# A change to a kernel

A Trainium2 kernel in raw Bass. Each change is traced through the code before it is run; then its result is given, and at the end why.

## The inputs

From the reference program:

~~~python
D_MODEL = 1024
BATCH = 1
SEQ = 512
DEPTH = 2
CHUNK = 64
Q_BLOCK = 128
N_MIXERS = 2
ATTN_HEADS = 8
ATTN_HEAD_DIM = 64
ATTN_WIDTH = ATTN_HEADS * 2 * ATTN_HEAD_DIM
ROPE_DIM = ATTN_HEAD_DIM // 4
ROPE_THETA = 500000.0
CONV_WIDTH = 3
CONV_CH = D_MODEL
D_FF = -(-8 * D_MODEL // (3 * 256)) * 256
ALPHA = (2 * DEPTH) ** 0.25
BETA = (8 * DEPTH) ** -0.25
N_ATTN_LAYERS = (DEPTH + 1) // 2
N_CONV_LAYERS = DEPTH // 2
LN_EPS = 1e-5
NEG_INF = -1e30
DEPTH_2 = 1
N_HEADS_ATTN = 8
N_KV_HEADS = 2
HEAD_DIM_ATTN = 64
ATTN_GROUP = N_HEADS_ATTN // N_KV_HEADS
WINDOW = 128
ATTN_BLOCK = WINDOW
N_REL_BUCKETS = 32
REL_MAX_DISTANCE = 128
N_HEADS_MLSTM = 4
HEAD_DIM_MLSTM = 128
MLSTM_CHUNK = 64
CONV_WIDTH_2 = 5
ATTN_Q_W = N_HEADS_ATTN * HEAD_DIM_ATTN
ATTN_KV_W = N_KV_HEADS * HEAD_DIM_ATTN
MLSTM_W = N_HEADS_MLSTM * HEAD_DIM_MLSTM
MLSTM_GATE_W = 2 * 2 * N_HEADS_MLSTM
MERGE_W = 2 * D_MODEL
D_IN_PROJ = sum(IN_SPLITS)
N_GROUPS = 4
EXPERTS_PER_GROUP = 8
TOP_K_EXPERT = 2
def setup_inputs(seed=0):
    out = dict(first_inputs(seed))
    for name, value in second_inputs(seed + 1).items():
        if name != "x":
            out[name + "_2"] = value
    return out
def setup_inputs(seed=0):
    import zlib
    import numpy as np
    out = dict(_drawn_inputs(seed))
    spreads = {}
    factors = {'attn_lambda_q2': 5.712,
     'attn_subln_g': 2.909,
     'norm1_g_2': 3.376,
     'attn_q_gain_2': 6.664,
     'attn_k_gain_2': 7.375,
     'attn_sink_2': 8.0,
     'mlstm_conv_b_2': 18.733,
     'mlstm_out_gain_2': 4.933,
     'merge_b_2': 7.072,
     'norm2_g_2': 2.704,
     'b_router_group_2': 3.343,
     'b_router_expert_2': 3.149}
    for name, (base, spread) in spreads.items():
        noise = np.random.default_rng([zlib.crc32(name.encode()), seed]).standard_normal(out[name].shape)
        drawn = base * np.exp(spread * noise) if base else spread * noise
        out[name] = __import__('jax').numpy.asarray(drawn.astype(out[name].dtype))
    for name, factor in factors.items():
        out[name] = (out[name] * factor).astype(out[name].dtype)
    return out
~~~

## The kernel

This version passes the check below. Parts that the changes do not touch are left out, as marked.

~~~python
import math
from contextlib import ExitStack, contextmanager
import numpy as np
import concourse.bass as bass
from concourse import mybir
F32 = mybir.dt.float32
F32R = mybir.dt.float32r
I32 = mybir.dt.int32
U32 = mybir.dt.uint32
ALU = mybir.AluOpType
ACT = mybir.ActivationFunctionType
AX_X = mybir.AxisListType.X
P = 128
SEQ = 512
TILES = SEQ // P
D = 1024
DC = D // P
BANKF = 512
# ... lines 19 to 23 left out
D_FF = 2816
FC = D_FF // P
ALPHA = 4.0 ** 0.25
LN_EPS = 1e-5
RMS_EPS = 1e-6
# ... lines 29 to 34 left out
BUCKETS = 32
# ... lines 36 to 56 left out
RING = 4
# ... lines 58 to 63 stand in the diff
        counts = (2, 2, 1, 2, 1) if n == 5 else (2, 2, 2, 2)
# ... lines 65 to 71 left out
class Count:
    def __init__(self, sem):
        self.sem, self.start, self.n, self.first = sem, 0, 0, 0
    def add(self, k=1):
        self.n += k
        return self.now
    @property
    def now(self):
        return self.start + self.n
    def mod(self, m):
        return (self.first + self.n) % m
# ... lines 83 to 86 left out
    first = {c: c.now for c in per}
# ... lines 88 to 94 left out
        c.start, c.n, c.first = first[c] + n * k, 0, first[c] + n * k
# ... lines 96 to 102 left out
def build(nc, A, out):
    ctx = ExitStack()
    with ctx:
        base = (nc.sbuf_base + 63) // 64 * 64
        at = [base]
        def place(name, shape, dt, where=at):
            size = int(np.prod(shape[1:])) * 4
            t = nc.alloc_sbuf_tensor_at(name, shape, dt, offset=where[0])
            where[0] += (size + 31) // 32 * 32
            return t
        def sem(name):
            return ctx.enter_context(nc.semaphore(name))
        wraw = place("wraw", [P, RING, 2, BANKF], F32)
        whi = place("whi", [P, RING, 2, BANKF], F32R)
        wlo = place("wlo", [P, RING, 2, BANKF], F32R)
# ... lines 118 to 129 stand in the diff
        arena = at[0]
        aa = [arena]
        qkT = place("qkT", [P, 16, SEQ], F32, aa)
        vtok = place("vtok", [P, TILES, D], F32, aa)
        qk = place("qk", [P, 2, TILES, BANKF], F32, aa)
# ... lines 135 to 140 stand in the diff
        lams = place("lams", [P, 8], F32, aa)
        osq = place("osq", [P, P], F32, aa)
        oss = place("oss", [P, U1], F32, aa)
        orstd = place("orstd", [P, U1], F32, aa)
        rl = place("rl", [P, U1, 2], F32, aa)
        ratio = place("ratio", [P, 2], F32, aa)
        gsub = place("gsub", [P, 2], F32, aa)
# ... lines 148 to 158 stand in the diff
        v2 = place("v2", [P, TILES, KVW], F32, ad)
# ... lines 160 to 162 left out
        tail = ad[0]
# ... lines 164 to 188 left out
        uhi = place("uhi", [P, DC, SEQ], F32R, au)
        ulo = place("ulo", [P, DC, SEQ], F32R, au)
# ... lines 191 to 235 left out
        before = gb[:, 1, 384:512]
# ... lines 237 to 239 left out
        g3 = place("g3", [P, D], F32, [af[0]])
# ... lines 241 to 244 left out
        x2d = nc.dram_tensor("x2d", [SEQ, D], F32, kind="Internal").ap()
        ps = ctx.enter_context(nc.psum_tensor("ps", [P, 8, BANKF], F32))
        w_loaded = [sem(f"w_loaded{s}") for s in range(RING)]
        w_hi = sem("w_hi")
        w_lo = sem("w_lo")
        w_used = sem("w_used")
        acc_free = sem("acc_free")
        tile_full = sem("tile_full")
        ms_ready = sem("ms_ready")
        sd_ready = sem("sd_ready")
        xn_ready = sem("xn_ready")
        xt_full = sem("xt_full")
        xt_hi = sem("xt_hi")
        xt_lo = sem("xt_lo")
        const_in = sem("const_in")
        x_in = sem("x_in")
        gb_in = sem("gb_in")
        dve_step = sem("dve_step")
        act_step = sem("act_step")
        lam_prod = sem("lam_prod")
        lam_exp = sem("lam_exp")
        rope_done = sem("rope_done")
# ... lines 267 to 281 left out
        ol_ready = sem("ol_ready")
        side_ready = sem("side_ready")
        k_hi = sem("k_hi")
        k_lo = sem("k_lo")
# ... lines 286 to 340 left out
        u_lo = sem("u_lo")
        x2_stored = [sem(f"x2_stored{n}") for n in range(2)]
# ... lines 343 to 376 left out
        wo = A["attn_w_o"][0].rearrange("(k p) n -> p k n", p=P)
        block = ctx.enter_context(nc.Block())
        @block.sync
        def _(sp):
# ... lines 381 to 388 left out
            def load(parts):
                j = pair[0]
                slot_free(j)
                for dst, src in parts(j % RING):
                    sp.dma_start(dst, src).then_inc(w_loaded[j % RING], 16)
                pair[0] += 1
            def moe_loads(sp):
                wx = A["l_expert"]
                sp.wait_ge(w_used, pair[0])
                def load_experts(ea, eb, i=None):
                    for s in range(SLOTS):
                        if i is not None:
                            sp.wait_ge(m_used, i * SLOTS + (s + 1))
                        src = wx[bass.ds(eb if s % 2 else ea, 1), s // 2, :, :].rearrange("e p n -> p (e n)")
# ... lines 403 to 409 stand in the diff
                def expert(n):
                    return sp.value_load(be[0:1, bass.ds(n, 1)], min_val=0, max_val=EXPERTS - 1)
                with sp.Fori(0, more) as i:
                    load_experts(expert(i * 2 + 2), expert(i * 2 + 3), i)
                sp.wait_ge(y_stored, more * 16 + 32)
                for t in range(TILES):
# ... lines 416 to 432 stand in the diff
                    for u in range(RING):
                        s = (j0 + u) % RING
                        sp.wait_ge(w_hi, g * RING + (j0 + u - RING + 1))
                        sp.wait_ge(w_lo, g * RING + (j0 + u - RING + 1))
# ... lines 437 to 439 left out
            def ffn_stream(layer):
                wg = A["ffn_w_gate"][layer].rearrange("(k p) n -> p k n", p=P)
                wu = A["ffn_w_up"][layer].rearrange("(k p) n -> p k n", p=P)
                wd = A["ffn_w_down"][layer].rearrange("(k p) n -> p k n", p=P)
# ... lines 444 to 455 stand in the diff
                for k in range(0, chunks, 2):
# ... lines 457 to 463 stand in the diff
            block_stream(w2, COL_K, 2 * KVW)
# ... lines 465 to 470 left out
            wbm = A["w_branch_mlstm_2"][0].rearrange("(k p) n -> p k n", p=P)
# ... lines 472 to 478 stand in the diff
        def _(act):
            loads = [Count(w_loaded[s]) for s in range(RING)]
            hi, step = Count(w_hi), Count(act_step)
# ... lines 482 to 521 stand in the diff
            act.dma_start(sinx[:, :, :, :], A["c_sin"]).then_inc(const_in, 16)
            for n, name in enumerate(("q1", "k1", "q2", "k2")):
                act.dma_start(lamv[:, n, :], A[f"attn_lambda_{name}"][0].partition_broadcast(P)).then_inc(const_in, 16)
            act.dma_start(gsub[:, 0:1], A["attn_subln_g"][0].rearrange("(e a) -> e a", a=1)).then_inc(const_in, 16)
            act.dma_start(gb[:, 0, :], A["ln1_g"][0].partition_broadcast(P)).then_inc(gb_in, 16)
# ... lines 527 to 538 left out
            act.wait_ge(lam_prod, 1)
# ... lines 540 to 545 stand in the diff
                    nk = (u // HEADS + 1) * P
# ... lines 547 to 549 left out
                    for c in range(2):
                        act.activation(prob[:, u % 2, c, 0:nk], ps[:, 2 * (u % 2) + c, 0:nk], ACT.Exp,
                                       bias=nmax[:, u % 2, c:c + 1],
# ... lines 553 to 560 left out
                if k >= 4:
# ... lines 562 to 564 left out
                    if u:
# ... lines 566 to 571 stand in the diff
                act.wait_ge(on_turned, b + 1)
# ... lines 573 to 580 stand in the diff
            free.add(6)
            def next_norm(g, b):
                act.dma_start(gb[:, 0, :], g.partition_broadcast(P)).then_inc(gb_in, 16)
                if b is not None:
                    act.dma_start(gb[:, 1, :], b.partition_broadcast(P)).then_inc(gb_in, 16)
            def product_groups(n, dmas, cols, take, keep, next_split):
                per = {c: RING for c in (hi, used)} | {c: 1 for c in (free, kh, side)}
                per |= {c: 16 * dmas for c in loads}
                def body(g, following):
# ... lines 590 to 596 left out
                    act.wait_ge(acc_free, free.add())
                    keep(g).then_inc(k_hi, 1)
# ... lines 599 to 617 stand in the diff
            product_groups(
# ... lines 619 to 632 stand in the diff
            act.dma_start(cut[:, :, :], A["c_cut"]).then_inc(vec_in, 16)
            n2s = Count(n2_sd)
            def root2(cols):
                act.wait_ge(n2_ms, n2s.now + 1)
# ... lines 637 to 724 left out
            for half in range(2):
                for _ in range(RING):
                    split()
                act.wait_ge(u_sum, half + 1)
                act.copy(uhi[:, 4 * half:4 * half + 4, :], mgs[:, 4 * half:4 * half + 4, :]).then_inc(u_hi, 1)
            for _ in range(RING):
                split()
# ... lines 732 to 738 stand in the diff
            more = act.value_load(be[0:1, UNITS:UNITS + 1], min_val=EXPERTS // 2 - 1, max_val=PAIRS - 1)
            def keep_tokens(n):
                act.wait_ge(xg_turned, n + 1)
                act.copy(mx[:, :, :].rearrange("p (b c) n -> p b (c n)", b=2), ps[:, 4:6, :]).then_inc(mx_ready, 1)
# ... lines 743 to 753 left out
# ... lines 754 to 779 stand in the diff
# ... lines 780 to 782 left out
            pool.tensor_tensor(gwlo[:, :, :, 0:4], g4, gwhi[:, :, :, 0:4].bitcast(F32), ALU.subtract).then_inc(gw_split, 1)
# ... lines 784 to 836 left out
        def _(dve):
            step = Count(dve_step)
            used, free, tfull = Count(w_used), Count(acc_free), Count(tile_full)
            ms, xn, xtlo = Count(ms_ready), Count(xn_ready), Count(xt_lo)
            gbs = Count(gb_in)
            def run(ins, count=step):
                ins.then_inc(count.sem, 1)
# ... lines 844 to 881 stand in the diff
# ... lines 882 to 958 left out
            def o_low(b):
                dve.wait_ge(oh_ready, b + 1)
                hiv = xhi[:, :, b * P:(b + 1) * P].rearrange("p (b c) n -> p b c n", b=2)
                lov = xlo[:, :, b * P:(b + 1) * P].rearrange("p (b c) n -> p b c n", b=2)
# ... lines 963 to 969 left out
# ... lines 970 to 976 stand in the diff
                    par = free.mod(2)
                    dve.wait_ge(w_used, used.add(RING))
# ... lines 979 to 981 left out
# ... lines 982 to 988 stand in the diff
                                                     ps[:, 4 * par + 2:4 * par + 4, :].rearrange("p b n -> p (b n)"), ALU.mult),
# ... lines 990 to 996 stand in the diff
            per_step = {step: 4}
# ... lines 998 to 1005 left out
            product_groups(
# ... lines 1007 to 1030 stand in the diff
            def head_norm(v, s, n, cols):
# ... lines 1032 to 1179 left out
            for half in range(2):
                ga_, gm_ = mgs[:, 4 * half:4 * half + 4, :], mgs[:, 8 + 4 * half:12 + 4 * half, :]
                for g in (ga_, gm_):
                    par = free.mod(2)
                    dve.wait_ge(w_used, used.add(2))
                    run(dve.tensor_tensor(g, g, ps[:, 4 * par:4 * par + 4, :], ALU.mult), free)
# ... lines 1186 to 1204 stand in the diff
            tok4 = lambda v, n: v.unsqueeze(1).to_broadcast([P, TILES, n])
# ... lines 1206 to 1317 left out
        def _(pe):
            pair = Count(w_used)
            xt = Count(xt_full)
            free, klo, xlow, xnr = Count(acc_free), Count(k_lo), Count(xt_lo), Count(xn_ready)
            def pair_ready(ahead=0):
                pe.wait_ge(w_lo, pair.now + 1 + ahead)
            def three(dst, ahi, alo, bhi, blo, start, stop):
                pe.matmul(dst, ahi, bhi, start=start, stop=False)
                pe.matmul(dst, ahi, blo, start=False, stop=False)
                return pe.matmul(dst, alo, bhi, start=False, stop=stop)
# ... lines 1328 to 1339 stand in the diff
                        for t in range(TILES):
                            tok = slice(t * P, (t + 1) * P)
# ... lines 1342 to 1345 left out
            def feature_group(banks, chunks=DC, first=0):
                par = free.mod(2)
                if free.first + free.n >= 2:
# ... lines 1349 to 1354 stand in the diff
                        for b in range(banks):
                            f = slice(b * P, (b + 1) * P)
                            mm = three(ps[:, 4 * par + b, :], whi[:, s, c, f], wlo[:, s, c, f],
                                       xhi[:, first + k, :], xlo[:, first + k, :], k == 0, k == chunks - 1)
# ... lines 1359 to 1402 stand in the diff
                               rows[0:BUCKETS + 1, 1, :], start=True, stop=True)
# ... lines 1404 to 1406 left out
            pe.wait_ge(const_in, 16 * 8)
# ... lines 1408 to 1414 stand in the diff
                token_group()
# ... lines 1416 to 1460 left out
            for b in range(TILES):
                pe.wait_ge(on_ready, b + 1)
# ... lines 1463 to 1479 stand in the diff
                token_group(cols)
# ... lines 1481 to 1610 left out
            pe.wait_ge(ym_lo, 1)
# ... lines 1612 to 1621 stand in the diff
                for k in range(DC):
# ... lines 1623 to 1696 left out
    half, exact = BUCKETS // 2, BUCKETS // 4
# ... lines 1698 to 1724 left out
        np.repeat(a.astype(np.float32).reshape(TILES, P, 1, HALF), 8, axis=2).transpose(1, 0, 2, 3))
# ... lines 1726 to 1741 left out
        for kind in range(2):
# ... lines 1743 to 1763 left out
    A = {name: nc.dram_tensor(name, a.shape, mybir.dt.from_np(a.dtype), kind="ExternalInput").ap()
         for name, a in arrays.items()}
# ... lines 1766 to 1769 left out
~~~

## The check

Each version is built for the chip and then run in the instruction-level simulator with its race detector on. The run must end, and the outputs must be finite and agree with the reference within bounds. A version can fail by a data race, a semaphore race, a deadlock, NaN or inf, wrong values, a read of memory that it has not written, or a refusal by the build. The simulator fills memory that was never written with NaN and refuses most reads of bytes that still belong to an earlier tile. The race detector takes semaphore waits and drains, with what follows from them, as order. Queue order serves between TensorE's matmuls and transposes, except in the row-tile case below; on another engine it does not order a compute instruction's write after an earlier compute instruction's read, whatever the distance. It also counts as data races, when nothing orders them, two engines on one PSUM bank and 32-partition quadrant, reads included; two matmuls from different row tiles of one tiling mode into one bank and quadrant; and two Pool instructions in which different Q7 cores both read or both write the same 16 partitions, the cores being counted from each operand's start partition. A wait on an engine's compute instruction covers its earlier compute instructions. Most reads of SBUF or PSUM bytes last written under another tensor's name are refused, padding included.

## Change 1, to the kernel above

~~~diff
--- before.py
+++ after.py
@@ -58,6 +58,7 @@
 U1 = TILES * HEADS
 PARTS = (5, 4, 5, 4, 5, 4, 5)
 KM, VM, OM, MG = 0, 1, 2, 3
+CONV_ORDER = (2, 3, 0, 1)
 def schedule():
     steps = []
     for g, n in enumerate(PARTS):
@@ -118,12 +119,14 @@
         xhi = place("xhi", [P, DC, SEQ], F32R)
         xlo = place("xlo", [P, DC, SEQ], F32R)
         hres = place("hres", [P, TILES, D], F32)
+        at_scr = at[0]
         scr = place("scr", [P, 2, D], F32)
         gb = place("gb", [P, 2, D], F32)
         ident = place("ident", [P, P], F32)
         stats = place("stats", [P, TILES, 2, 6], F32)
         mv = place("mv", [P, TILES, 2], F32)
         rstd = place("rstd", [P, TILES], F32)
+        epsc = place("epsc", [P, 2], F32)
         nmax = place("nmax", [P, 2, 2], F32)
         lsum = place("lsum", [P, 2, 2], F32)
         rsum = place("rsum", [P, 2, 2], F32)
@@ -135,6 +138,7 @@
         prob = place("prob", [P, 2, 2, SEQ], F32, aa)
         attn = place("attn", [P, 2, SEQ], F32, aa)
         attnT = place("attnT", [P, 2, SEQ], F32, aa)
+        at_cos = aa[0]
         cosx = place("cosx", [P, TILES, 8, HALF], F32, aa)
         sinx = place("sinx", [P, TILES, 8, HALF], F32, aa)
         lamv = place("lamv", [P, 4, DH], F32, aa)
@@ -148,11 +152,18 @@
         af = [arena]
         hhi = place("hhi", [P, FC, SEQ], F32R, af)
         hlo = place("hlo", [P, FC, SEQ], F32R, af)
+        down_hi = [hhi[:, 2 * i:2 * i + 2, :] for i in range(RING)]
+        down_lo = [hlo[:, 2 * i:2 * i + 2, :] for i in range(RING)]
+        wo_at = (at_scr, at_cos, arena, arena + 8192)
+        wo_hi = [place(f"wo_hi{i}", [P, 2, BANKF], F32R, [wo_at[i]])[:, :, :] for i in range(RING)]
+        wo_lo = [place(f"wo_lo{i}", [P, 2, BANKF], F32R, [wo_at[i] + 4096])[:, :, :] for i in range(RING)]
         ac = [arena]
         yhi = place("yhi", [P, DC, SEQ], F32R, ac)
         ylo = place("ylo", [P, DC, SEQ], F32R, ac)
         upad = place("upad", [P, 2 + SEQ], F32, ac)
         cw = place("cw", [P, 3, DC], F32, ac)
+        cout_hi = [place(f"cout_hi{i}", [P, 2, BANKF], F32R, ac)[:, :, :] for i in range(RING)]
+        cout_lo = [place(f"cout_lo{i}", [P, 2, BANKF], F32R, ac)[:, :, :] for i in range(RING)]
         ad = [arena]
         q2T = place("q2T", [P, HEADS // 2, SEQ], F32, ad)
         k2T = place("k2T", [P, KVH, SEQ], F32, ad)
@@ -403,7 +414,7 @@
                         sp.dma_start(wexp[s][:, :], src).then_inc(m_loaded[s], 16)
                 load_experts(0, 1)
                 for t in range(TILES):
-                    sp.wait_ge(xn_ready, 16 + t + 1)
+                    sp.wait_ge(xn_ready, 32 + 2 * (t + 1))
                     sp.dma_start(x2d[t * P:(t + 1) * P, :], scr[:, t % 2, :]).then_inc(x2_stored[t % 2], 16)
                 sp.wait_ge(routed, 1)
                 more = sp.value_load(be[0:1, UNITS:UNITS + 1], min_val=EXPERTS // 2 - 1, max_val=PAIRS - 1)
@@ -416,17 +427,18 @@
                     for k in range(TOP):
                         sp.dma_start(wexp[2 * t + k][:, 0:D], y2d[k * SEQ + t * P:k * SEQ + (t + 1) * P, :]).then_inc(y_in[t], 16)
                 for t in range(TILES):
-                    sp.wait_ge(xn_ready, 20 + t + 1)
+                    sp.wait_ge(xn_ready, 40 + t + 1)
                     sp.dma_start(out[0, t * P:(t + 1) * P, :], hres[:, t, :]).then_inc(out_done, 16)
                 sp.wait_ge(out_done, 16 * TILES)
-            def rows_stream(w, chunks):
-                for k in range(0, chunks, 2):
-                    for half in range(2):
-                        load(lambda s: [(wraw[:, s, :, :], w[:, k:k + 2, half * BANKF:(half + 1) * BANKF])])
+            def rows_stream(w, chunks, tail, halves):
+                steps = [(k, half) for k in range(0, chunks - tail, 2) for half in range(2)]
+                steps += [(k, half) for half in halves for k in range(chunks - tail, chunks, 2)]
+                for k, half in steps:
+                    load(lambda s: [(wraw[:, s, :, :], w[:, k:k + 2, half * BANKF:(half + 1) * BANKF])])
             for g in range(6):
                 for k in range(0, DC, 2):
                     load(lambda s: [(wraw[:, s, :, :], wq[:, k:k + 2, g * BANKF:(g + 1) * BANKF])])
-            rows_stream(wo, DC)
+            rows_stream(wo, DC, DC, (0, 1))
             def looped(n, parts):
                 j0 = pair[0]
                 with sp.Fori(0, n) as g:
@@ -444,12 +456,12 @@
                 H = BANKF // 2
                 looped(FC // 2, lambda g, u, s: [(wraw[:, s, :, part * H:(part + 1) * H], w[:, 2 * u:2 * u + 2, bass.ds(g * H, H)])
                                                  for part, w in enumerate((wg, wu))])
-                rows_stream(wd, FC)
+                rows_stream(wd, FC, 2 * RING, (1, 0))
             ffn_stream(0)
             wc = A["conv_w_in"][0].rearrange("(k p) (three n) -> p k three n", p=P, three=3)
             looped(DC, lambda g, u, s: [(wraw[:, s, :, part * P:(part + 1) * P], wc[:, 2 * u:2 * u + 2, part, bass.ds(g * P, P)])
                                         for part in range(3)])
-            rows_stream(A["conv_w_out"][0].rearrange("(k p) n -> p k n", p=P), DC)
+            rows_stream(A["conv_w_out"][0].rearrange("(k p) n -> p k n", p=P), DC, DC, (1, 0))
             ffn_stream(1)
             w2 = A["w_in_2"][0].rearrange("(k p) n -> p k n", p=P)
             def block_stream(w, c0, cols, chunks=DC):
@@ -457,7 +469,7 @@
                     load(lambda s: [(wraw[:, s, :, 0:cols], w[:, k:k + 2, c0:c0 + cols])])
             block_stream(w2, COL_Q, QW)
             sp.wait_ge(rel_stored, 16)
-            sp.wait_ge(xn_ready, 16)
+            sp.wait_ge(xn_ready, 32)
             for h in range(HEADS):
                 src = relrows[h, P - 1:P - 1 + P * (NREL - 1)].rearrange("(q c) -> q c", c=NREL - 1)[:, 0:3 * P]
                 sp.dma_start(relb[:, h, :], src).then_inc(relb_in, 16)
@@ -472,7 +484,7 @@
             for half in range(2):
                 block_stream(wba, half * BANKF, BANKF, 4)
                 block_stream(wbm, half * BANKF, BANKF, 4)
-            rows_stream(A["w_out_2"][0].rearrange("(k p) n -> p k n", p=P), DC)
+            rows_stream(A["w_out_2"][0].rearrange("(k p) n -> p k n", p=P), DC, RING, (0, 1))
             moe_loads(sp)
             return
         @block.scalar
@@ -482,40 +494,36 @@
             used = Count(w_used)
             xthi = Count(xt_hi)
             sd = Count(sd_ready)
-            def split(cols=BANKF, dmas=1, slot=None):
+            def split(cols=BANKF, dmas=1, behind=RING, dst=None):
                 s = hi.mod(RING)
                 act.wait_ge(w_loaded[s], loads[s].add(16 * dmas))
-                if hi.first + hi.n >= RING:
-                    act.wait_ge(w_used, hi.now - (RING - 1))
-                act.copy(whi[:, s, :, 0:cols], wraw[:, s, :, 0:cols]).then_inc(w_hi, 1)
+                if dst is None and hi.first + hi.n >= RING:
+                    act.wait_ge(w_used, hi.now - (behind - 1))
+                act.copy(whi[:, s, :, 0:cols] if dst is None else dst, wraw[:, s, :, 0:cols]).then_inc(w_hi, 1)
                 hi.add()
             def xt_split(t):
-                act.wait_ge(xt_full, xthi.now + 1)
-                act.copy(xhi[:, :, t * P:(t + 1) * P].rearrange("p (b c) n -> p b c n", b=2),
-                         ps[:, 2 * t:2 * t + 2, :].rearrange("p b (c n) -> p b c n", c=4)).then_inc(xt_hi, 1)
-                xthi.add()
-            def roots(t):
-                t_ = t
-                act.wait_ge(ms_ready, sd.now + 1)
-                act.activation(rstd[:, t:t + 1], mv[:, t, 1:2], ACT.Sqrt).then_inc(sd_ready, 1)
-                sd.add()
-            def norm_tail(next_split, per_tile=1):
-                for _ in range(per_tile):
-                    roots(0)
-                for _ in range(per_tile):
-                    roots(1)
-                xt_split(0)
-                for _ in range(per_tile):
-                    roots(2)
-                xt_split(1)
-                for _ in range(per_tile):
-                    roots(3)
-                next_split()
-                next_split()
-                xt_split(2)
-                xt_split(3)
-                next_split()
-                next_split()
+                for b in range(2):
+                    act.wait_ge(xt_full, xthi.now + 1)
+                    act.copy(xhi[:, 4 * b:4 * b + 4, t * P:(t + 1) * P],
+                             ps[:, 2 * t + b, :].rearrange("p (c n) -> p c n", c=4)).then_inc(xt_hi, 1)
+                    xthi.add()
+            def roots(t, kinds):
+                for kind in kinds:
+                    act.wait_ge(ms_ready, sd.now + 1)
+                    act.activation(rstd[:, t:t + 1], mv[:, t, 1:2], ACT.Sqrt, bias=epsc[:, kind:kind + 1],
+                                   scale=1.0 if kind == 0 else 1.0 / D).then_inc(sd_ready, 1)
+                    sd.add()
+            def norm_tail(next_split, kinds=(0,), order=(0, 1, 2, 3)):
+                roots(order[0], kinds)
+                roots(order[1], kinds)
+                xt_split(order[0])
+                xt_split(order[1])
+                roots(order[2], kinds)
+                for _ in range(RING):
+                    next_split()
+                xt_split(order[2])
+                roots(order[3], kinds)
+                xt_split(order[3])
             act.dma_start(ident[:, :], A["c_ident"]).then_inc(const_in, 16)
             act.dma_start(hres[:, :, :], A["x"][0].rearrange("(t p) d -> p t d", p=P)).then_inc(x_in, 16)
             act.dma_start(cosx[:, :, :, :], A["c_cos"]).then_inc(const_in, 16)
@@ -540,6 +548,9 @@
             act.activation(lams[:, 2:4], lams[:, 0:2], ACT.Exp).then_inc(lam_exp, 1)
             for _ in range(RING):
                 split()
+            act.wait_ge(rope_done, 4)
+            split(dst=wo_hi[0])
+            split(dst=wo_hi[1])
             for k in range(U1 + 4):
                 if k < U1:
                     u = k
@@ -566,6 +577,8 @@
                         act.wait_ge(o_sq, u)
                     act.activation(osq[:, :], otok[:, b, h * P:(h + 1) * P], ACT.Square,
                                    accum_out=oss[:, u:u + 1]).then_inc(o_sq, 1)
+            split(dst=wo_hi[2])
+            split(dst=wo_hi[3])
             act.wait_ge(oms_ready, 1)
             act.activation(orstd[:, :], oss[:, :], ACT.Sqrt).then_inc(osd_ready, 1)
             for b in range(TILES):
@@ -573,8 +586,6 @@
                 act.activation(xhi[:, :, b * P:(b + 1) * P].rearrange("p (b c) n -> p b c n", b=2),
                                ps[:, 2 * b:2 * b + 2, :].rearrange("p b (c n) -> p b c n", c=4),
                                ACT.Identity, scale=gsub[:, 1:2]).then_inc(oh_ready, 1)
-            for _ in range(RING):
-                split()
             used.add(24 + 8)
             free, kh = Count(acc_free), Count(k_hi)
             side = Count(side_ready)
@@ -599,19 +610,25 @@
                     kh.add()
                 groups(act, n - 1, per, lambda g: body(g, lambda: split(cols=cols, dmas=dmas)))
                 body(n - 1, next_split)
-            def ffn(next_split, per_tile=1):
+            def ffn(next_split, kinds=(0,)):
                 product_groups(
                     FC // 2, 2, BANKF,
                     lambda par: act.activation(scr[:, 0, :], ps[:, 4 * par:4 * par + 2, :].rearrange("p b n -> p (b n)"), ACT.Silu),
                     lambda g: act.copy(hhi[:, bass.ds(g * 2, 2), :].rearrange("p c n -> p (c n)"), scr[:, 1, :]),
                     lambda: split())
-                for _ in range(FC - RING):
+                first = hi.now - RING
+                for _ in range(FC - 3 * RING):
                     split()
+                for i in range(RING):
+                    act.wait_ge(w_used, first + 2 * (i + 1))
+                    split(dst=down_hi[i])
+                for _ in range(RING):
+                    split(behind=2 * RING)
                 used.add(FC)
-                norm_tail(next_split, per_tile)
-            norm_tail(lambda: split(dmas=2))
+                norm_tail(next_split, kinds)
+            norm_tail(lambda: split(dmas=2, behind=2 * RING))
             next_norm(A["ln2_g"][0], A["ln2_b"][0])
-            ffn(lambda: split(cols=3 * P, dmas=3))
+            ffn(lambda: split(cols=3 * P, dmas=3, behind=2 * RING))
             next_norm(A["ln1_g"][1], A["ln1_b"][1])
             for k in range(3):
                 act.dma_start(cw[:, k, :], A["l_conv_w"][:, k, :]).then_inc(cw_in, 16)
@@ -619,14 +636,14 @@
                 DC, 3, 3 * P,
                 lambda par: act.copy(scr[:, 0, 0:SEQ], ps[:, 4 * par + 2, :]),
                 lambda g: act.copy(yhi[:, bass.ds(g, 1), :].rearrange("p c n -> p (c n)"), scr[:, 1, 0:SEQ]),
-                lambda: split())
-            for _ in range(DC - RING):
-                split()
+                lambda: split(dst=cout_hi[hi.n % RING]))
+            for _ in range(RING):
+                split(behind=2 * RING)
             used.add(DC)
-            norm_tail(lambda: split(dmas=2))
+            norm_tail(lambda: split(dmas=2, behind=2 * RING), order=CONV_ORDER)
             next_norm(A["ln2_g"][1], A["ln2_b"][1])
             act.dma_start(g3[:, :], A["norm1_g_2"][0].partition_broadcast(P)).then_inc(g3_in, 16)
-            ffn(lambda: split(), 2)
+            ffn(lambda: split(behind=2 * RING), (0, 1))
             act.dma_start(gb[:, 0, :], A["norm2_g_2"][0].partition_broadcast(P)).then_inc(gb_in, 16)
             act.dma_start(gwraw[:, :, :], A["w_in_2"][0].rearrange("(k p) n -> p k n", p=P)[:, :, COL_GATE:COL_MG]).then_inc(gw_in, 16)
             act.dma_start(vecs[:, :], A["l_vecs"]).then_inc(vec_in, 16)
@@ -732,7 +749,7 @@
             act.dma_start(rwraw[:, :, :], A["l_router"].rearrange("(k p) n -> p k n", p=P)).then_inc(route_in, 16)
             act.dma_start(gb[:, 1, 256:648], A["c_route"]).then_inc(route_in, 16)
             act.dma_start(rbias, A["l_router_b"].partition_broadcast(P)).then_inc(route_in, 16)
-            norm_tail(lambda: None)
+            norm_tail(lambda: None, (1,))
             act.wait_ge(e_arg, 1)
             act.activation(earg[:, :, :], earg[:, :, :], ACT.Exp).then_inc(e_exp, 1)
             act.wait_ge(routed, 1)
@@ -754,26 +771,35 @@
         @block.gpsimd
         def _(pool):
             lo = Count(w_lo)
-            def split(cols=BANKF, slot=None):
+            def split(cols=BANKF, dst=None):
                 s = lo.mod(RING)
                 pool.wait_ge(w_hi, lo.now + 1)
-                pool.tensor_tensor(wlo[:, s, :, 0:cols], wraw[:, s, :, 0:cols],
-                                   whi[:, s, :, 0:cols].bitcast(F32), ALU.subtract).then_inc(w_lo, 1)
+                h, l = dst or (whi[:, s, :, 0:cols], wlo[:, s, :, 0:cols])
+                pool.tensor_tensor(l, wraw[:, s, :, 0:cols], h.bitcast(F32), ALU.subtract).then_inc(w_lo, 1)
                 lo.add()
+            def extra_splits(his, los):
+                for dst in zip(his, los):
+                    split(dst=dst)
             def splits(n, cols=BANKF):
                 with turns(pool, n // RING, {lo: RING}):
                     for _ in range(RING):
                         split(cols)
                 for _ in range(n % RING):
                     split(cols)
-            splits(6 * 4 + 8)
-            splits(FC // 2 * 4 + FC)
+            splits(6 * 4 + 4)
+            extra_splits(wo_hi, wo_lo)
+            splits(FC // 2 * 4 + FC - 2 * RING)
+            extra_splits(down_hi, down_lo)
+            splits(RING)
             splits(DC * 4, 3 * P)
-            splits(8)
-            splits(FC // 2 * 4 + FC)
+            extra_splits(cout_hi, cout_lo)
+            splits(RING)
+            splits(FC // 2 * 4 + FC - 2 * RING)
+            extra_splits(down_hi, down_lo)
+            splits(RING)
             splits(4)
             pool.wait_ge(gw_in, 16)
-            pool.wait_ge(xn_ready, 4 * 4)
+            pool.wait_ge(xn_ready, 4 * 8)
             pool.memset(gwhi[:, :, :, :].bitcast(F32), 0.0).then_inc(pool_step, 1)
             pool.memset(gwlo[:, :, :, :].bitcast(F32), 0.0).then_inc(pool_step, 1)
             pool.wait_ge(pool_step, 2)
@@ -844,38 +870,47 @@
                 dve.wait_ge(count.sem, count.add())
             relk = Count(rel_kept)
             def xt_low(t):
-                dve.wait_ge(xt_hi, xtlo.now + 1)
-                hiv = xhi[:, :, t * P:(t + 1) * P].rearrange("p (b c) n -> p b c n", b=2)
-                lov = xlo[:, :, t * P:(t + 1) * P].rearrange("p (b c) n -> p b c n", b=2)
-                run(dve.tensor_tensor(lov, ps[:, 2 * t:2 * t + 2, :].rearrange("p b (c n) -> p b c n", c=4),
-                                      hiv.bitcast(F32), ALU.subtract), xtlo)
-            def layer_norm_tile(t, alpha, chunks, last=None):
-                if t < TILES - 1:
-                    dve.wait_ge(tile_full, tfull.add())
-                else:
-                    dve.wait_ge(w_used, used.add(chunks))
+                for b in range(2):
+                    dve.wait_ge(xt_hi, xtlo.now + 1)
+                    hiv, lov = (x[:, 4 * b:4 * b + 4, t * P:(t + 1) * P] for x in (xhi, xlo))
+                    run(dve.tensor_tensor(lov, ps[:, 2 * t + b, :].rearrange("p (c n) -> p c n", c=4),
+                                          hiv.bitcast(F32), ALU.subtract), xtlo)
+            def ln_half(t, a):
+                h = hres[:, t, a * BANKF:(a + 1) * BANKF]
+                run(dve.scalar_tensor_tensor(h, h, ALPHA, ps[:, 2 * t + a, :], ALU.mult, ALU.add))
+                run(dve.bn_stats(stats[:, t, a, :], h))
+            def ln_rest(t, last=None):
                 h = hres[:, t, :]
-                run(dve.scalar_tensor_tensor(h.rearrange("p (a n) -> p a n", a=2), h.rearrange("p (a n) -> p a n", a=2),
-                                             alpha, ps[:, 2 * t:2 * t + 2, :], ALU.mult, ALU.add))
-                for a in range(2):
-                    run(dve.bn_stats(stats[:, t, a, :], h[:, a * BANKF:(a + 1) * BANKF]))
-                run(dve.bn_aggr(mv[:, t, :], stats[:, t, :, :].rearrange("p a s -> p (a s)")))
-                run(dve.tensor_scalar(mv[:, t, 1:2], mv[:, t, 1:2], LN_EPS, None, ALU.add), ms)
+                run(dve.bn_aggr(mv[:, t, :], stats[:, t, :, :].rearrange("p a s -> p (a s)")), ms)
+                if gb_due[0]:
+                    dve.wait_ge(gb_in, gbs.add(gb_due[0]))
+                    gb_due[0] = 0
+                run(dve.scalar_tensor_tensor(h, h, mv[:, t, 0:1], gb[:, 0, :], ALU.subtract, ALU.mult))
                 dve.wait_ge(sd_ready, ms.now)
                 run(dve.reciprocal(rstd[:, t:t + 1], rstd[:, t:t + 1]))
-                if t == 0:
-                    dve.wait_ge(gb_in, gbs.add(32))
-                run(dve.scalar_tensor_tensor(h, h, mv[:, t, 0:1], gb[:, 0, :], ALU.subtract, ALU.mult))
-                run(dve.scalar_tensor_tensor(h, h, rstd[:, t:t + 1], gb[:, 1, :], ALU.mult, ALU.add), last or xn)
-            def norm_stage(tile):
-                tile(0)
-                tile(1)
-                xt_low(0)
-                tile(2)
-                xt_low(1)
-                tile(3)
-                xt_low(2)
-                xt_low(3)
+                for a in range(2):
+                    c = slice(a * BANKF, (a + 1) * BANKF)
+                    run(dve.scalar_tensor_tensor(h[:, c], h[:, c], rstd[:, t:t + 1], gb[:, 1, c], ALU.mult, ALU.add), last or xn)
+            def norm_stage(chunks, half, rest, tail=2 * RING, order=(0, 1, 2, 3)):
+                end = used.add(chunks)
+                for n, t in enumerate(order[:3]):
+                    dve.wait_ge(tile_full, tfull.add())
+                    half(t, 0)
+                    half(t, 1)
+                    rest(t)
+                    if n:
+                        xt_low(order[n - 1])
+                t = order[3]
+                dve.wait_ge(w_used, end - tail // 2)
+                half(t, 0)
+                xt_low(order[2])
+                dve.wait_ge(w_used, end)
+                half(t, 1)
+                rest(t)
+                xt_low(t)
+            gb_due = [32]
+            run(dve.memset(epsc[:, 0:1], LN_EPS))
+            run(dve.memset(epsc[:, 1:2], RMS_EPS))
             for half in range(2):
                 dve.wait_ge(rel_full, half + 1)
                 run(dve.tensor_copy(relkept[:, 4 * half:4 * half + 4, :], ps[:, 4 * half:4 * half + 4, :]), relk)
@@ -970,7 +1005,7 @@
             scale_o(3)
             o_low(2)
             o_low(3)
-            norm_stage(lambda t: layer_norm_tile(t, ALPHA, DC))
+            norm_stage(DC, ln_half, ln_rest)
             side, kh, kl = Count(side_ready), Count(k_hi), Count(k_lo)
             def product_groups(n, make, low):
                 def body(g):
@@ -982,7 +1017,7 @@
                     run(low(g), kl)
                 groups(dve, n, {used: RING, side: 1, kh: 1, free: 1, kl: 1} | per_step, body)
             per_step = {}
-            def ffn(tile=None):
+            def ffn(rest=ln_rest):
                 product_groups(
                     FC // 2,
                     lambda g, par: dve.tensor_tensor(scr[:, 1, :], scr[:, 0, :],
@@ -990,7 +1025,8 @@
                     lambda g: dve.tensor_tensor(hlo[:, bass.ds(g * 2, 2), :].rearrange("p c n -> p (c n)"), scr[:, 1, :],
                                                 hhi[:, bass.ds(g * 2, 2), :].rearrange("p c n -> p (c n)").bitcast(F32),
                                                 ALU.subtract))
-                norm_stage(tile or (lambda t: layer_norm_tile(t, ALPHA, FC)))
+                gb_due[0] = 32
+                norm_stage(FC, ln_half, rest)
             ffn()
             run(dve.memset(upad[:, 0:2], 0.0))
             dve.wait_ge(cw_in, 48)
@@ -1007,24 +1043,24 @@
                 DC, gated,
                 lambda g: dve.tensor_tensor(ylo[:, bass.ds(g, 1), :].rearrange("p c n -> p (c n)"), scr[:, 1, 0:SEQ],
                                             yhi[:, bass.ds(g, 1), :].rearrange("p c n -> p (c n)").bitcast(F32), ALU.subtract))
-            norm_stage(lambda t: layer_norm_tile(t, ALPHA, DC))
+            gb_due[0] = 32
+            norm_stage(DC, ln_half, ln_rest, order=CONV_ORDER)
             per_step = {}
-            xf = Count(xt_full)
-            xf.add(16)
-            def rms_tile(t, gain, base):
+            def rms_scale(t, gain):
                 h, x = hres[:, t, :], scr[:, t % 2, :]
-                if t >= 2:
-                    dve.wait_ge(xt_full, base + t - 1)
-                run(dve.tensor_tensor_reduce(x, h, h, 1.0, 0.0, ALU.mult, ALU.add, mv[:, t, 0:1]))
-                run(dve.tensor_scalar(mv[:, t, 1:2], mv[:, t, 0:1], 1.0 / D, RMS_EPS, ALU.mult, ALU.add), ms)
                 dve.wait_ge(sd_ready, ms.now)
                 run(dve.reciprocal(rstd[:, t:t + 1], rstd[:, t:t + 1]))
-                run(dve.scalar_tensor_tensor(x, h, rstd[:, t:t + 1], gain, ALU.mult, ALU.mult), xn)
+                for a in range(2):
+                    c = slice(a * BANKF, (a + 1) * BANKF)
+                    run(dve.scalar_tensor_tensor(x[:, c], h[:, c], rstd[:, t:t + 1], gain[:, c], ALU.mult, ALU.mult), xn)
             def both_norms(t):
-                layer_norm_tile(t, ALPHA, FC, last=step)
+                ln_rest(t, last=step)
                 if t == 0:
                     dve.wait_ge(g3_in, 16)
-                rms_tile(t, g3[:, :], 16)
+                if t >= 2:
+                    dve.wait_ge(xt_full, 32 + 2 * (t - 1))
+                run(dve.tensor_tensor_reduce(scr[:, t % 2, :], hres[:, t, :], hres[:, t, :], 1.0, 0.0, ALU.mult, ALU.add, mv[:, t, 1:2]), ms)
+                rms_scale(t, g3[:, :])
             ffn(both_norms)
             dve.wait_ge(vec_in, 32)
             n2m, n2d = Count(n2_ms), Count(n2_done)
@@ -1186,19 +1222,22 @@
                 run(dve.tensor_tensor(ga_, ga_, gm_, ALU.add), us)
                 dve.wait_ge(u_hi, half + 1)
                 run(dve.tensor_tensor(ulo[:, 4 * half:4 * half + 4, :], ga_, uhi[:, 4 * half:4 * half + 4, :].bitcast(F32), ALU.subtract), ul)
-            def add_tile(t):
-                if t < TILES - 1:
-                    dve.wait_ge(tile_full, tfull.add())
+            def add_half(t, a):
+                c = slice(a * BANKF, (a + 1) * BANKF)
+                h, x = hres[:, t, c], scr[:, t % 2, c]
+                run(dve.tensor_tensor(h, h, ps[:, 2 * t + a, :], ALU.add))
+                if t >= 2 and a == 0:
+                    dve.wait_ge(xt_full, 40 + 2 * (t - 1))
+                    dve.wait_ge(x2_stored[t % 2], 16)
+                if a == 0:
+                    run(dve.tensor_tensor_reduce(x, h, h, 1.0, 0.0, ALU.mult, ALU.add, mv[:, t, 0:1]))
                 else:
-                    dve.wait_ge(w_used, used.add(DC))
-                h = hres[:, t, :].rearrange("p (a n) -> p a n", a=2)
-                run(dve.tensor_tensor(h, h, ps[:, 2 * t:2 * t + 2, :], ALU.add))
+                    run(dve.tensor_tensor_reduce(x, h, h, 1.0, mv[:, t, 0:1], ALU.mult, ALU.add, mv[:, t, 1:2]), ms)
+            def add_rest(t):
                 if t == 0:
                     dve.wait_ge(gb_in, gbs.add(16))
-                if t >= 2:
-                    dve.wait_ge(x2_stored[t % 2], 16)
-                rms_tile(t, gb[:, 0, :], 20)
-            norm_stage(add_tile)
+                rms_scale(t, gb[:, 0, :])
+            norm_stage(DC, add_half, add_rest, tail=RING)
             dve.wait_ge(route_in, 48)
             dve.wait_ge(logits_full, 1)
             lg = ps[:, 0, 0:TILES * ROUTE].rearrange("p (t n) -> p t n", n=ROUTE)
@@ -1328,12 +1367,23 @@
             def turn(t, src):
                 for c in range(DC):
                     mm = pe.transpose(ps[:, 2 * t + c // 4, (c % 4) * P:(c % 4 + 1) * P], src[:, c * P:(c + 1) * P], ident[:, :])
-                mm.then_inc(xt_full, 1)
-                xt.add()
+                    if c % 4 == 3:
+                        mm.then_inc(xt_full, 1)
+                        xt.add()
+            def turn_normed(t, source=None):
+                src = source(t) if source else hres[:, t, :]
+                for b in range(2):
+                    pe.wait_ge(xn_ready, xnr.add())
+                    for c in range(4 * b, 4 * b + 4):
+                        mm = pe.transpose(ps[:, 2 * t + b, (c % 4) * P:(c % 4 + 1) * P], src[:, c * P:(c + 1) * P], ident[:, :])
+                    mm.then_inc(xt_full, 1)
+                    xt.add()
             def token_group(cols=BANKF, chunks=DC):
                 par = free.mod(2)
                 for u in range(chunks // 2):
                     pair_ready()
+                    if u == 2:
+                        pe.wait_ge(xt_lo, xlow.now)
                     s = pair.mod(RING)
                     for c in range(2):
                         k = 2 * u + c
@@ -1349,6 +1399,8 @@
                     pe.wait_ge(acc_free, free.now - 1)
                 for u in range(chunks // 2):
                     pair_ready()
+                    if u == 2:
+                        pe.wait_ge(xt_lo, xlow.now)
                     s = pair.mod(RING)
                     for c in range(2):
                         k = 2 * u + c
@@ -1359,44 +1411,66 @@
                     mm.then_inc(w_used, 1)
                     pair.add()
                 free.add()
-            def turn_normed(source=None):
-                for t in range(TILES):
-                    pe.wait_ge(xn_ready, xnr.add())
-                    turn(t, source(t) if source else hres[:, t, :])
-                pe.wait_ge(xt_lo, xlow.add(TILES))
-            def ffn(source=None):
+            def ffn(source=None, middle=RING):
                 groups(pe, FC // 2, {pair: RING, free: 1}, lambda g: feature_group(4))
-                pe.wait_ge(acc_free, free.now)
-                pe.wait_ge(k_lo, klo.add(FC // 2))
-                row_sums(hhi, hlo, FC)
-                turn_normed(source)
-            def row_sums(ahi, alo, chunks):
-                steps = [(k, half) for k in range(0, chunks, 2) for half in range(2)]
-                body, last = steps[:-RING], steps[-RING:]
-                for n, (k0, half) in enumerate(body):
-                    pair_ready()
-                    s = pair.mod(RING)
+                base = klo.now
+                row_sums(hhi, hlo, FC, list(zip(down_hi, down_lo)), source, middle=middle,
+                         ready=lambda k, t: pe.wait_ge(k_lo, base + k // 2 + 1))
+                klo.add(FC // 2)
+            def row_sums(ahi, alo, chunks, extra, source=None, ready=None, halves=(1, 0), order=(0, 1, 2, 3), middle=RING):
+                tail = RING + len(extra)
+                def products(t, half, k0, bhi, blo):
                     for c in range(2):
-                        for t in range(TILES):
-                            tok = slice(t * P, (t + 1) * P)
-                            mm = three(ps[:, 2 * t + half, :], ahi[:, k0 + c, tok], alo[:, k0 + c, tok],
-                                       whi[:, s, c, :], wlo[:, s, c, :], k0 + c == 0, False)
-                    mm.then_inc(w_used, 1)
-                    pair.add()
-                for t in range(TILES):
-                    tok = slice(t * P, (t + 1) * P)
-                    for n, (k0, half) in enumerate(last):
-                        if t == 0:
+                        tok = slice(t * P, (t + 1) * P)
+                        mm = three(ps[:, 2 * t + half, :], ahi[:, k0 + c, tok], alo[:, k0 + c, tok],
+                                   bhi[:, c, :], blo[:, c, :], k0 + c == 0, k0 + c == chunks - 1)
+                    return mm
+                ring = lambda n: (whi[:, (pair.mod(RING) + n) % RING, :, :], wlo[:, (pair.mod(RING) + n) % RING, :, :])
+                pe.wait_ge(acc_free, free.now - 1)
+                late = (free.first + free.n - 1) % 2
+                if chunks > tail:
+                    for tiles in ((2 - 2 * late, 3 - 2 * late), (2 * late, 2 * late + 1)):
+                        for n in range(2):
                             pair_ready(n)
-                        s = (pair.mod(RING) + n) % RING if t < 3 else pair.mod(RING)
-                        for c in range(2):
-                            mm = three(ps[:, 2 * t + half, :], ahi[:, k0 + c, tok], alo[:, k0 + c, tok],
-                                       whi[:, s, c, :], wlo[:, s, c, :], k0 + c == 0, k0 + c == chunks - 1)
-                        if t == TILES - 1:
+                            if tiles[0] == 2 * late:
+                                pe.wait_ge(acc_free, free.now)
+                            for t in tiles:
+                                ready(0, t)
+                                mm = products(t, n, 0, *ring(n))
+                            if tiles[0] == 2 * late:
+                                mm.then_inc(w_used, 1)
+                    pair.add(2)
+                    for k0 in range(2, chunks - tail, 2):
+                        for half in range(2):
+                            pair_ready()
+                            ready(k0, 0)
+                            for t in range(TILES):
+                                mm = products(t, half, k0, *ring(0))
                             mm.then_inc(w_used, 1)
                             pair.add()
-                    if t < TILES - 1:
+                ks = range(chunks - tail, chunks, 2)
+                steps = [(half, k0) for half in halves for k0 in ks]
+                kept = list(extra) + [ring(len(extra) + n) for n in range(RING)] if halves[0] == 1 else [ring(n) for n in range(RING)] + list(extra)
+                steps = [(n, half, k0, kept[n]) for n, (half, k0) in enumerate(steps)]
+                for p, t in enumerate(order):
+                    pe.wait_ge(acc_free, free.now - (1 if chunks <= tail and t // 2 != late else 0))
+                    mine = steps if p < 3 else sorted(steps, key=lambda a: (a[1], a[0]))
+                    for m, (n, half, k0, (bhi, blo)) in enumerate(mine):
+                        if p == 0:
+                            pair_ready(n)
+                        ready(k0, t)
+                        mm = products(t, half, k0, bhi, blo)
+                        if p == 3:
+                            mm.then_inc(w_used, 1)
+                            if m == middle - 1:
+                                turn_normed(order[2], source)
+                    if p < 3:
                         mm.then_inc(tile_full, 1)
+                    if p in (1, 2):
+                        turn_normed(order[p - 1], source)
+                pair.add(tail)
+                turn_normed(order[3], source)
+                pe.wait_ge(xt_lo, xlow.add(2 * TILES) - 1)
             pe.wait_ge(rel_in, 32)
             for h in range(HEADS):
                 mm = pe.matmul(ps[:, h, :], rows[0:BUCKETS + 1, 0, h:h + 1].to_broadcast([BUCKETS + 1, P]),
@@ -1408,7 +1482,7 @@
             pe.wait_ge(x_in, 16)
             for t in range(TILES):
                 turn(t, hres[:, t, :])
-            pe.wait_ge(xt_lo, xlow.add(TILES))
+            pe.wait_ge(xt_lo, xlow.add(2 * TILES))
             for g in range(6):
                 if g >= 2:
                     pe.wait_ge(acc_free, g - 1)
@@ -1463,17 +1537,16 @@
                 for h in range(HEADS):
                     mm = pe.transpose(ps[:, 2 * b + h // 4, (h % 4) * P:(h % 4 + 1) * P], otok[:, b, h * P:(h + 1) * P], ident[:, :])
                 mm.then_inc(on_turned, 1)
-            pe.wait_ge(ol_ready, TILES)
-            row_sums(xhi, xlo, DC)
-            turn_normed()
+            pe.wait_ge(acc_free, free.now)
+            row_sums(xhi, xlo, DC, list(zip(wo_hi, wo_lo)), halves=(0, 1), ready=lambda k, t: pe.wait_ge(ol_ready, t + 1))
             ffn()
             groups(pe, DC, {pair: RING, free: 1}, lambda g: feature_group(3))
-            pe.wait_ge(acc_free, free.now)
-            pe.wait_ge(k_lo, klo.add(DC))
-            row_sums(yhi, ylo, DC)
-            turn_normed()
+            base = klo.now
+            row_sums(yhi, ylo, DC, list(zip(cout_hi, cout_lo)), order=CONV_ORDER,
+                     ready=lambda k, t: pe.wait_ge(k_lo, base + k + 2))
+            klo.add(DC)
             normed = lambda t: scr[:, t % 2, :]
-            ffn(normed)
+            ffn(normed, middle=6)
             def token_cols(cols):
                 if free.first + free.n >= 2:
                     pe.wait_ge(acc_free, free.now - 1)
@@ -1612,10 +1685,9 @@
             for half in range(2):
                 for branch in range(2):
                     feature_group(4, 4, 4 * branch)
-            pe.wait_ge(acc_free, free.now)
-            pe.wait_ge(u_lo, 2)
-            row_sums(uhi, ulo, DC)
-            turn_normed(normed)
+            row_sums(uhi, ulo, DC, [], normed, halves=(0, 1), middle=2,
+                     ready=lambda k, t: pe.wait_ge(u_lo, k // 4 + 1))
+            pe.wait_ge(xt_lo, xlow.now)
             pe.wait_ge(rw_split, 1)
             for t in range(TILES):
                 tok = slice(t * P, (t + 1) * P)
~~~

### Trace

1. Inventory in diff order.
- Places: `epsc`; aliases `down_hi/lo` (hhi/hlo chunks 0..7); `wo_hi/lo` at `at_scr`, `at_cos`, `arena`, `arena + 8192`; `cout_hi/lo` behind `cw`.
- Sync: `rows_stream` gains a tail with halves kept apart; `xn_ready` constants 16→32, 20→40.
- ScalarE: `split` gains `behind` and `dst`; `xt_split` goes per bank; `roots` folds eps in; `norm_tail` is reordered; wo, down and conv-out tails get extra targets.
- Pool: matching `extra_splits`; wait `4 * 8`.
- VectorE: `xt_low` per bank; `ln_half`/`ln_rest`; new `norm_stage`; `add_half` chains a reduce.
- TensorE: `turn_normed` per bank; `row_sums` rewritten; `xt_lo` waited at count minus 1 and again at `u == 2`; some `acc_free` waits become per tile and the `k_lo` waits per chunk pair.

2. Does the stream order match the consumer? Down: FC=22, tail 8, so the body is k=0..12, 14 pairs, then half 1 for k=14..20, then half 0. ScalarE does 4 prefetched + `FC - 3 * RING` = 10 ring splits, then 4 `down_hi`, then 4 ring. `kept` for halves (1,0) is extra, then `ring(4+n)`. Pair 18+n goes to slot (18+n)%4 on both sides. Conv-out is 4 extra then 4 ring; `hi.n % RING` runs 0..3, as the loop exit sets `c.n` to 0. Wo is half 0 ring (the 4 splits before attention), half 1 extra, and Pool does 28 then 4. W_out_2 is 4 body pairs and 4 tail. All agree.

3. Are ring slots overwritten early? Down split 18+n last used its slot at 10+n; `hi.now - (behind - 1)` with 8 gives w_used ≥ 11+n, which means 10+n is consumed. The following norm split 22+n reuses the slot of 18+n yet waits only for 15+n. In the last tile, though, `sorted(..., key=(half, n))` issues half 0 first, so the first four tail increments (15..18) are exactly the ring entries. Conv is the same; wo has half 0 in the ring, and it also comes first. No overwrite.

4. Is hhi still read when `down_hi[i]` lands? `first` = w_hi count minus 4 = start of the down pairs. i=0 waits first+2 (k=0, both halves) and writes chunks 0,1; i=3 waits first+8 and writes 6,7. Pool follows w_hi. The tail reads chunks 14..21. Sound.

5. Placement of wo. Set 0 takes 4096+4096 = 8192 bytes, exactly `scr`. Sets 2 and 3 take the first 16384 bytes of qkT (32768), written after all score-dependent exps on ScalarE. Set 1 takes 8192 bytes from `at_cos`. If HALF is 32, cosx+sinx are 4096+4096 and fit exactly; `act.wait_ge(rope_done, 4)` covers their readers. If HALF is 8, they are 2048 bytes, and wo_hi[1] would land on lamv, lams, osq, oss, orstd and part of rl, with gsub under wo_lo[1]. HALF's definition is left out (lines 19 to 23), and so are the VectorE users of scr during attention. This remains open; the printed lines do not prove an overlap. The next place, `at_cos + 8192` = arena+90112, is just where g3 begins.

6. PSUM at the front of `row_sums`. After ffn 1 free=17, late=0: tiles 2,3 (banks 4-7) start at acc_free ≥ 16, and tiles 0,1 wait for 17. Group 16 used par 0, so banks 4-7 are the older ones. For conv free=25, late=0, order 2,3,0,1, with `now-1` for tiles 2,3 and `now` for 0,1. For ffn 2 free=36, late=1: tiles 0,1 first. Each matches. w_used is incremented only on the second tile pair, after both reads.

7. Is the relaxed `xt_lo ... - 1` a bank conflict? The missing increment is VectorE's read of bank 2t+1 of the last tile. After wo: par 0, banks 0-3, against bank 7. After ffn 1: par 1, but `feature_group(3)` writes banks 4,5,6; bank 7 is untouched and bank 6's read is counted. After conv: par 1 with banks 4-7, but CONV_ORDER ends with tile 1, bank 3. After ffn 2: free=36, par 0, against bank 7. Chunks 4..7 are first read at u=2, where `pe.wait_ge(xt_lo, xlow.now)` stands. The router products have a full wait. Closed.

8. Last tile: VectorE waits `end - tail // 2`, i.e. 4 tail increments (2 for w_out_2), so bank 2t is finished while TensorE writes 2t+1. These are different banks. `turn_normed` writes bank 2t+b only after xn_ready, behind all VectorE reads of tile t.

9. Deadlock? TensorE: p=1 turns order[0], p=2 turns order[1], p=3 turns order[2] mid-way. ScalarE: roots 0,1, xt_split 0,1, roots 2, four splits (need w_used up to the 4th tail product, issued before the turn), xt_split 2, roots 3, xt_split 3. VectorE: tile 2 needs roots 2, which needs turn 1, issued after tile 2's products. Tile 3's root follows xt_split 2, fed by the mid-way turn, which needs only tile 2's norm. With middle=6 the turn still comes before the last two products, and VectorE waits for no later one. No cycle.

10. Counts. xt_full: 8 initially, then 16, 24, 32, 40; `32 + 2 * (t - 1)` and `40 + 2 * (t - 1)` cover tile t-2's two turns before scr is reused. xn_ready: 8, 16, 24, 32, 40; the new constants 32, `32 + 2 * (t + 1)`, `40 + t + 1` agree. ms and sd: kinds (0,1) give two per tile in ScalarE's order; (1,) gives one.

11. Data. `epsc` memsets precede the first ms increment, which ScalarE waits for. `(h-mean)*g` then `*rstd + b` is the same norm. Sqrt with scale 1/D and bias eps equals the removed arithmetic. gb refills follow the last xt_split, which follows both last-tile halves. `ready` for conv is base+k+2, for ffn base+k//2+1, for u k//4+1: right. Wo waits `ol_ready` t+1 before overwriting tile t's banks. xhi columns of tile t are rewritten only after its products.

12. The chained reduce passes `mv[:, t, 0:1]` as initial value. The Trainium skill (VectorE, scalar operands) allows a [P,1] scalar operand; whether the builder takes it in this argument is not shown. `layer_norm_tile`, `rms_tile` and `xf` are gone; uses in left-out lines cannot be checked.

13. Weighing: slots, banks, counts and waits close even where they are deliberately relaxed. The riskiest new access is wo set 1 on the rope tables, guarded by `act.wait_ge(rope_done, 4)`; its size rests on unseen HALF. Were it 8, clobbered attention scalars would show as a race or a foreign read. The exact 8192-byte stride favours a fit, so a pass is forecast.

Verdict before the run: it passes the check (chance of passing: 66 in 100).

### Result

The version failed with a data race.

~~~text
RaceCondition: Single-core race (core 0)
WRITE(wo_hi1_84) without proper synchronization with prior op READ(lams_74) which is DVE instruction #50, but this WRITE is only synchronized with DVE instructions through #49.
Prior Instruction I-3182 : DVE TensorTensor wait:S[lam_exp]>=1 out=[dt.float32@lams_74_set+4:[[8, 128], [1, 1]]] in=[dt.float32@lams_74_set+3:[[8, 128], [1, 1]], dt.float32@lams_74_set+2:[[8, 128], [1, 1]]] op=AluOpType.subtract  update:S[dve_step]++1
Current Instruction I-1094 : ACT TensorCopy wait:S[w_loaded1]>=128 out=[dt.float32r@wo_hi1_84_set:[[1024, 128], [1, 1024]]] in=[dt.float32@wraw_49_set+1024:[[4096, 128], [1, 1024]]]  update:S[w_hi]++1
~~~

## Trying a fix

Step 5 raised this clash as its `HALF` = 8 case. `cosx`, `sinx` and `lamv` take 3072 bytes, so 4096-byte `wo_hi1` covers `lams`; VectorE instruction #50 reads it, while ScalarE's wait reaches only #49. Set 1 needs dead bytes: `arena + 16384`, still `qkT`, once its scores are consumed.

~~~diff
--- before.py
+++ after.py
@@ -139,5 +139,4 @@
         attn = place("attn", [P, 2, SEQ], F32, aa)
         attnT = place("attnT", [P, 2, SEQ], F32, aa)
-        at_cos = aa[0]
         cosx = place("cosx", [P, TILES, 8, HALF], F32, aa)
         sinx = place("sinx", [P, TILES, 8, HALF], F32, aa)
@@ -155,5 +154,5 @@
         down_hi = [hhi[:, 2 * i:2 * i + 2, :] for i in range(RING)]
         down_lo = [hlo[:, 2 * i:2 * i + 2, :] for i in range(RING)]
-        wo_at = (at_scr, at_cos, arena, arena + 8192)
+        wo_at = (at_scr, arena + 16384, arena, arena + 8192)
         wo_hi = [place(f"wo_hi{i}", [P, 2, BANKF], F32R, [wo_at[i]])[:, :, :] for i in range(RING)]
         wo_lo = [place(f"wo_lo{i}", [P, 2, BANKF], F32R, [wo_at[i] + 4096])[:, :, :] for i in range(RING)]
@@ -551,5 +550,4 @@
             act.wait_ge(rope_done, 4)
             split(dst=wo_hi[0])
-            split(dst=wo_hi[1])
             for k in range(U1 + 4):
                 if k < U1:
@@ -578,4 +576,5 @@
                     act.activation(osq[:, :], otok[:, b, h * P:(h + 1) * P], ACT.Square,
                                    accum_out=oss[:, u:u + 1]).then_inc(o_sq, 1)
+            split(dst=wo_hi[1])
             split(dst=wo_hi[2])
             split(dst=wo_hi[3])
~~~

Set 1 now ends at `arena + 24576`, inside the 32768 bytes of `qkT`, and is written after the last score exponentials. Split order and counts stay, Pool still follows `w_hi`, and no new space is taken. TensorE needs these pairs only after attention, so no cycle arises. What remains open is whether left-out attention lines use `scr`, where set 0 stays, and faults the first one hid in the rewritten norms. A pass is somewhat likelier than not. Chance of passing: 72 in 100.

The patched version deadlocked.

~~~text
DeadlockException: Deadlock detected!
simulate(): machine quiescent with 55 timeline(s) still parked — deadlock:
  core 0 I-11690: parked on DeviceAcquire { device: Engine { engine: PE, component: WAIT_STAGE }, role: OTHER, parts: DeviceParts { mask: 65535, mode: 0 } }
  core 0 I-11690: parked on SemWait { wait: SyncWait { sync_type: semaphore, id: 111, ant_name: Some("xn_ready"), wait_mode: sem_ge_imm, wait_value: Some(37), wait_reg: None }, receive_overhead_ns: 29 }
  core 0 I-11691: parked on DeviceAcquire { device: Engine { engine: PE, component: WAIT_STAGE }, role: OTHER, parts: DeviceParts { mask: 65535, mode: 0 } }
  core 0 I-11692: parked on DeviceAcquire { device: Engine { engine: PE, component: WAIT_STAGE }, role: OTHER, parts: DeviceParts { mask: 65535, mode: 0 } }
[cut]
~~~

### A second try, on top of the first

The run shows no race now; the first fault is gone and a deadlock it hid appears. TensorE is parked on `xn_ready` >= 37, the first half of tile 2 in the last norm: 32 from four norms, 4 for tiles 0 and 1, plus 1. With `middle=2`, the `w_out_2` sums turn tile 2 after two of the last tile's four increments. VectorE cannot norm tile 2 before `x2_stored[0]` reaches 16. SyncE issues that store only after `sp.wait_ge(w_used, pair[0])`, which needs the two increments behind the turn. That closes the cycle; the turn moved by the change sets it off. The message is cut before the SyncE and VectorE entries, so this rests on the code. The first two stores must precede the wait; the expert loads must stay behind it.

~~~diff
--- before.py
+++ after.py
@@ -405,5 +405,4 @@
             def moe_loads(sp):
                 wx = A["l_expert"]
-                sp.wait_ge(w_used, pair[0])
                 def load_experts(ea, eb, i=None):
                     for s in range(SLOTS):
@@ -412,8 +411,13 @@
                         src = wx[bass.ds(eb if s % 2 else ea, 1), s // 2, :, :].rearrange("e p n -> p (e n)")
                         sp.dma_start(wexp[s][:, :], src).then_inc(m_loaded[s], 16)
-                load_experts(0, 1)
-                for t in range(TILES):
+                def store_tile(t):
                     sp.wait_ge(xn_ready, 32 + 2 * (t + 1))
                     sp.dma_start(x2d[t * P:(t + 1) * P, :], scr[:, t % 2, :]).then_inc(x2_stored[t % 2], 16)
+                store_tile(0)
+                store_tile(1)
+                sp.wait_ge(w_used, pair[0])
+                load_experts(0, 1)
+                store_tile(2)
+                store_tile(3)
                 sp.wait_ge(routed, 1)
                 more = sp.value_load(be[0:1, UNITS:UNITS + 1], min_val=EXPERTS // 2 - 1, max_val=PAIRS - 1)
~~~

Stores 0 and 1 wait only for `xn_ready` 34 and 36, reached before TensorE parks, so tile 2 can be normed and turned and the last products can run. The expert loads still follow every `w_used` increment, and stores 2 and 3 wait for norms that need nothing from SyncE's later work. All counts are unchanged. The remaining risk is a later race or wrong value in the expert stage, which no run has reached yet. Chance of passing: 77 in 100.

The patched version passed the check.

The run passes with both patches; it does not test either one alone, and the patched version was not run on a chip. Both faults are cured. Set 1's splits now wait until after attention, and the expert loads stand behind two stores. "The first two stores must precede the wait" is too strong: only store 0 closes the cycle, since store 1 serves tile 3. That the expert loads need the wait rests on left-out lines.

## Why change 1 failed

Bytes may be reused once every read and every write of each old tensor in the range is ordered before the new write; that follows from the check's statement. Before the change no weight split was placed on the attention scalars. A chip would be harmed: by the Trainium skill's architecture page the engines run in parallel and meet only through semaphores. Even in a lucky order, ScalarE's later Square writes to `osq` and `oss` would overwrite the stored weights (not run).

The deadlock has its own rule: a queue issues in program order, so a store behind a wait inherits what that wait needs. Before the change, tile 2's turn followed all the `w_used` increments, so SyncE could pass `sp.wait_ge(w_used, pair[0])` first and still store in time.

The trace in hindsight. Step 5 had the failing case in hand ("If HALF is 8, they are 2048 bytes") and named `lams` among the victims. It left the case open because HALF's definition is not printed. The inputs point to it: `ATTN_HEAD_DIM` is 64, `ROPE_DIM = ATTN_HEAD_DIM // 4` is 16, and half of that is 8, if the name means half of `ROPE_DIM`. The 32 that was needed would exceed `ROPE_DIM` itself, and even HALF 16 would put `lamv` and `lams` under `wo_lo[1]`.

Step 13 took "the exact 8192-byte stride" as favouring a fit. That stride is only the size of one hi and lo pair, and arena+90112 is the end of `hhi` and `hlo`. Neither tells the size of the rope tables.

Step 9 ended with "No cycle", but it followed TensorE, ScalarE and VectorE only. Step 10 counted `xn_ready` for SyncE's stores and did not ask what stands before them in that queue. `add_half` waits for `x2_stored`, so SyncE belonged in the walk, and the case to walk was `middle=2` of the `w_out_2` sums, not only `middle=6`. The patched version changes both places.

To carry over. When a change lays a new buffer over old ones, add up each old tensor's bytes from the printed shapes and input constants, list all tensors that the new range covers, and match the guarding wait to the last use of every one of them. When it moves a wait earlier, follow the wait through every queue, DMA issuers included, with all the waits that stand in front of the needed instruction.
